# A change to a kernel

A Trainium2 kernel in raw Bass. Each change is traced through the code before it is run; then its result is given, and at the end why.

## The inputs

From the reference program:

~~~python
D_MODEL = 1024
BATCH = 1
SEQ = 512
DEPTH = 2
CTX_LEN = 256
GRID_W = 64
N_EVEN = (DEPTH + 1) // 2
N_ODD = DEPTH // 2
EPS = 1e-6
D_FOURIER = D_MODEL // 2
N_FOURIER_GROUPS = 4
FOURIER_GROUP_DIM = D_FOURIER // N_FOURIER_GROUPS
D_HYENA = D_MODEL // 2
HYENA_EMB_DIM = 33
HYENA_BANDS = (HYENA_EMB_DIM - 1) // 2
HYENA_FILTER_WIDTH = 64
HYENA_TARGET = 1e-2
HYENA_FAST_DECAY_PCT = 0.3
HYENA_SLOW_DECAY_PCT = 1.5
HYENA_MIN_DECAY = math.log(HYENA_TARGET) / HYENA_FAST_DECAY_PCT
HYENA_MAX_DECAY = math.log(HYENA_TARGET) / HYENA_SLOW_DECAY_PCT
MLA_HEADS = 16
Q_LORA_RANK = 256
KV_LORA_RANK = 128
QK_NOPE_DIM = 64
QK_ROPE_DIM = 32
V_HEAD_DIM = 64
QK_HEAD_DIM = QK_NOPE_DIM + QK_ROPE_DIM
ROPE_THETA = 10000.0
Q_BLOCK = 128
D_FF = 2816
N_MEM = 256
DA_HEADS = 4
DA_HEAD_DIM = 64
DA_V_DIM = 2 * DA_HEAD_DIM
DA_WIDTH = DA_HEADS * DA_V_DIM
HG_HEADS = 4
HG_DK = 128
HG_DV = 128
HG_WIDTH = HG_HEADS * HG_DV
HG_CHUNK = 64
HG_MIN_FORGET = 1e-20
MX_HEADS = 4
CONV_W = 3
def setup_inputs(seed=0):
    out = dict(first_inputs(seed))
    for name, value in second_inputs(seed + 1).items():
        if name != "x":
            out[name + "_2"] = value
    return out
def setup_inputs(seed=0):
    import zlib
    import numpy as np
    out = dict(_drawn_inputs(seed))
    spreads = {}
    factors = {'ctx': 3.252,
     'norm1': 7.996,
     'norm2': 33.733,
     'b_mod': 3.244,
     'ffn_conv_b': 64.0,
     'hy_conv_b': 8.0,
     'hy_filt_b1': 8.0,
     'hy_filt_b2': 8.0,
     'hy_filt_b3': 8.0,
     'hy_freq': 8.0,
     'mla_q_a_norm': 63.108,
     'mla_kv_a_norm': 64.0,
     'mla_q_norm': 58.258,
     'mla_k_norm': 64.0,
     'da_lambda_2': 3.129,
     'da_norm_g_2': 33.149,
     'hg_lb_fwd_2': 8.0,
     'hg_lb_bwd_2': 8.0,
     'hg_norm_g_2': 29.293,
     'conv_b_2': 6.651,
     'mem_2': 4.727,
     'w_mem_kv_2': 4.661}
    for name, (base, spread) in spreads.items():
        noise = np.random.default_rng([zlib.crc32(name.encode()), seed]).standard_normal(out[name].shape)
        drawn = base * np.exp(spread * noise) if base else spread * noise
        out[name] = __import__('jax').numpy.asarray(drawn.astype(out[name].dtype))
    for name, factor in factors.items():
        out[name] = (out[name] * factor).astype(out[name].dtype)
    return out
~~~

## The kernel

This version passes the check below. Parts that the changes do not touch are left out, as marked.

~~~python
import math
from contextlib import ExitStack
from functools import partial
from itertools import chain, count
import numpy as np
import concourse.bass as bass
from concourse import mybir
ALU = mybir.AluOpType
ACT = mybir.ActivationFunctionType
AX = mybir.AxisListType.X
F32 = mybir.dt.float32
F32R = mybir.dt.float32r
# ... lines 13 to 24 left out
SPLITS = 3
# ... lines 26 to 28 left out
PCOLS = {}
# ... lines 30 to 36 left out
    PCOLS[_n] = _at
    _at += _w
NP = _at
ROWS = {"mla_q_norm": 0, "mla_k_norm": 96, "da_norm_g_2": 192, "hg_norm_g_2": 448, "da_lambda_2": 704}
NROW = 1216
# ... lines 42 to 45 left out
    def up(self, *key):
        self.n += 1
        if key:
            assert Steps.counted or key not in self.value, key
            self.value[key] = self.n
        return self.sem, 1
    def at(self, *key):
        if not Steps.counted:
            return self.sem, self.value.get(key, 0)
        return self.sem, self.value[key]
    def now(self):
        return self.sem, self.n
# ... lines 58 to 73 left out
        self.turn, self.holder, self.kept = list(range(8)), [None] * 8, set()
# ... lines 75 to 88 left out
    def take(self, *key):
        b = next(x for x in self.turn if x not in self.kept)
        self.turn.remove(b)
        self.turn.append(b)
        self.former[key], self.holder[b] = self.holder[b], key
        self.place[key] = b
        return b
# ... lines 96 to 104 left out
        up = steps.up(*name)
        self.empty[key] = (steps.sem, steps.n)
        return up
    def free(self, *key):
        before = self.former[key]
        if before is None:
            return None, 0
        return self.empty[before] if Steps.counted else (None, 0)
class Nothing:
    def __getattr__(self, name):
        return self
    def __call__(self, *args, **kw):
        return self
# ... lines 118 to 120 left out
    def wait_ge(self, sem, value):
        if value > self.met.get(id(sem), 0):
            self.met[id(sem)] = value
            self.e.wait_ge(sem, value)
# ... lines 125 to 144 left out
class Ring:
# ... lines 146 to 151 left out
    def raw(self, src, n, parts=128):
        if self.n == len(self.order):
            self.order.append((src, parts, n))
        self.n += 1
        return self.n - 1
# ... lines 157 to 161 left out
    def next(self):
        self.p += 1
        self.ask(self.p + SPLITS)
        return self.p - 1
    def here(self, name):
        at = self.beside.setdefault(self.n, [])
        if name not in at:
            at.append(name)
    def ap(self, r):
        src, parts, n = self.order[r]
        return self.tile[0:parts, r % SLOTS, 0:n]
    def landed(self, r):
        return self.sems[r % SLOTS], 16 * (r // SLOTS + 1)
    def frees(self, r, steps, *name):
        up = steps.up(*name)
        self.freed[r] = (steps.sem, steps.n)
        return up
# ... lines 179 to 182 left out
        self.high, self.low = high, low
# ... lines 184 to 187 left out
        self.key, self.units = key, units
        self.last, self.kt = units[-1][0], units[-1][2]
class Linear:
    def __init__(self, ring, name):
        self.ring, self.name, self.groups = ring, name, []
    def group(self, key, srcs):
        units = []
# ... lines 195 to 199 left out
    def rows(self, src, n0, n1, kt, per=8, k0=0, kind="n"):
# ... lines 201 to 205 left out
    def crossed(self, src, n, kt, per):
        units = [[] for _ in range(n)]
# ... lines 208 to 213 left out
def last_of(gen):
    for _ in gen:
        pass
def program(nc, dr, out):
    ctx = ExitStack()
    with ctx:
# ... lines 220 to 225 left out
        ringt = sb("ring", [128, SLOTS, SLOT])
        pv = sb("pv", [128, NP])
        rows = sb("rows", [128, NROW])
        mods = [sb("mod0", [128, 48, 2]), sb("mod1", [128, 48, 2])]
# ... lines 230 to 233 left out
        ident = sb("ident", [128, 128])
        ones = sb("ones", [128, 128])
        masks = sb("masks", [128, 5 * 128], U8)
        T = sb("T", [128, NT, 512])
        WH = sb("WH", [128, SPLITS, SLOT], F32R)
        WL = sb("WL", [128, SPLITS, SLOT], F32R)
# ... lines 240 to 246 left out
        bank = Banks()
        ring = Ring(ringt, [sem(f"ring{i}_landed") for i in range(SLOTS)])
        works = {}
        for w_ in ("split", "mod", "norm", "lin", "filt", "four", "hyena", "ffn", "mla", "att", "turn", "da", "mem",
                   "hgrn", "start"):
            works[w_] = Work(sem, w_)
        split, mod, nm, lin, filt, four = (works[x] for x in ("split", "mod", "norm", "lin", "filt", "four"))
# ... lines 254 to 260 stand in the diff
        def col(name, i, parts=128):
            return pv[0:parts, PCOLS[name] + i:PCOLS[name] + i + 1]
        def buf(off, *dims):
            n = 1
            for d in dims:
                n *= d
            assert off + n <= ARENA, (off, n)
            a = AR[:, off:off + n]
            if len(dims) == 2:
                a = a.rearrange("p (a b) -> p a b", a=dims[0])
            elif len(dims) == 3:
                a = a.rearrange("p (a b c) -> p a b c", a=dims[0], b=dims[1])
            return a
# ... lines 274 to 297 left out
        L_ffn0 = ffn_plan("ffn0", "ffn_w_up", "ffn_w_down", 0, 2)
# ... lines 299 to 318 left out
        def rest_v(dve, p):
            n, r = ring.splits[p][1], ring.place.get(p, 0)
            dve.wait_ge(*split.a.at("high", p))
            dve.tensor_tensor(WL[:, p % SPLITS, 0:n], ring.ap(r), WH[:, p % SPLITS, 0:n],
                              ALU.subtract).then_inc(*ring.frees(r, split.v, "low", p))
        def cast_to(act, upto):
            while ring.cast <= min(upto, len(ring.splits) - 1):
# ... lines 326 to 329 left out
                act.wait_ge(*ring.landed(r))
                if p >= SPLITS:
                    act.wait_ge(*split.pe.at("used", p - SPLITS))
                act.copy(WH[:, p % SPLITS, 0:n], ring.ap(r)).then_inc(*split.a.up("high", p))
        def rest_to(pool, upto):
            while ring.rest <= min(upto, len(ring.splits) - 1):
# ... lines 336 to 341 left out
                pool.wait_ge(*split.a.at("high", p))
                pool.tensor_tensor(WL[:, p % SPLITS, 0:n], ring.ap(r), WH[:, p % SPLITS, 0:n],
                                   ALU.subtract).then_inc(*ring.frees(r, split.g, "low", p))
        def pair_pe(pe, L, ins, pair):
            last_of(pair_pieces_pe(pe, L, ins, pair))
        def pair_pieces_pe(pe, L, ins, pair):
# ... lines 348 to 353 left out
            for k in range(pair[0].kt):
# ... lines 355 to 365 left out
                for g, streams, bs, p in opened:
                    for i, (get, N, ready) in enumerate(streams):
                        pe.wait_ge(*ready.low(k))
# ... lines 369 to 372 left out
        def unit_pe(pe, L, g, unit, streams, bs, order=None):
# ... lines 374 to 377 left out
            for k in order:
                c = slice((k - k0) * 128, (k - k0) * 128 + 128)
                high, low = WH[:, p % SPLITS, c], WL[:, p % SPLITS, c]
# ... lines 381 to 393 left out
        def unit_pieces_pe(pe, L, g, stream, b):
            (p, k0, k1), = g.units
            get, N, ready = stream
            assert ring.next() == p
            pe.wait_ge(*split.g.at("low", p))
# ... lines 399 to 425 left out
        def token_tiles_pe(pe, L, g, ready):
            bs = [bank.take(L.name, g.key, t) for t in range(4)]
            bank.kept.update(bs)
            for p, k0, k1 in g.units:
                assert ring.next() == p
                pe.wait_ge(*low_done(p))
                for k in range(k0, k1):
                    c = slice((k - k0) * 512, (k - k0) * 512 + 512)
                    high, low = WH[:, p % SPLITS, c], WL[:, p % SPLITS, c]
# ... lines 435 to 437 left out
                    for t in range(4):
# ... lines 439 to 441 left out
                        pe.matmul(PS[bs[t]][:, :], xh[:, tt], high, k == 0, False)
                        pe.matmul(PS[bs[t]][:, :], xh[:, tt], low, False, False)
                        m = pe.matmul(PS[bs[t]][:, :], xl[:, tt], high, False, k == 7)
                    if k == k1 - 1:
                        m.then_inc(*split.pe.up("used", p))
                    if k == 7:
                        bank.kept.difference_update(bs)
# ... lines 449 to 455 stand in the diff
            b = bank.take_in("mod", "mod", c) if "mod" in bank.pools else bank.take("mod", c)
            pe.wait_ge(*bank.free("mod", c))
            for q in range(4):
                r = ring.raw(dr["w_mod"][c // 12][c % 12][q], 1024)
                pe.wait_ge(*ring.landed(r))
                for j in range(2):
                    k = 2 * q + j
                    o = PS[b][32 * (k % 4):32 * (k % 4) + 32, :]
                    m = pe.matmul(o, cs[:, k, :], ring.ap(r)[:, j * 512:j * 512 + 512], k < 4, k >= 4)
                m.then_inc(*ring.frees(r, mod.pe, "row", c, q))
                yield
        def rows_pe(pe, c):
            last_of(row_pieces_pe(pe, c))
        def turned_pe(pe, c, b, at):
            pe.wait_ge(*mod.a.at("row", c))
            for j in range(4):
                o = PS[b][:, at + 2 * j:at + 2 * j + 2]
                m = pe.matmul(o, row_of(c)[:, j * 128:j * 128 + 128], pick[:, 0:2], True, True)
            m.then_inc(*mod.pe.up("turned", c))
        def row_a(act, c):
            act.wait_ge(*mod.pe.at("row", c, 3))
            i = PLACE[c]
            if i >= 2:
                act.wait_ge(*mod.pe.at("turned", next(x for x in PLACE if PLACE[x] == i - 2)))
            act.copy(row_of(c), ps("mod", c)[:, :]).then_inc(*bank.emptied(("mod", c), mod.a, "row", c))
        def added_v(dve, key, c, n):
            i, f = c // 12, c % 12
            at = PCOLS["b_mod"] + 48 * i + 4 * f
            dve.wait_ge(*mod.pe.at("turned", c + n - 1))
            dve.tensor_tensor(mods[i][:, 4 * f:4 * f + 4 * n, :],
                              ps(*key)[:, 0:8 * n].rearrange("p (a b) -> p a b", b=2),
                              pv[:, at:at + 4 * n].unsqueeze(2).to_broadcast([128, 4 * n, 2]),
                              ALU.add).then_inc(*bank.emptied(key, mod.v, "added", c))
        MIXER_CHUNKS = (None, 4, 5, 6, None, None, None, 7, 8, 9)
        def adaln_pe(pe, chunks, apart=False):
# ... lines 491 to 495 left out
            pe.wait_ge(*mod.a.at("cond"))
            pe.wait_ge(*mod.v.at("pick"))
# ... lines 498 to 507 left out
        def adaln_a(act, chunks):
            for c in chunks:
                if c is not None:
                    row_a(act, c)
                yield
        def adaln_v(dve, chunks):
            before = None
            for c in chunks:
                if before is not None:
                    added_v(dve, ("mod_t", before), before, 1)
# ... lines 518 to 555 stand in the diff
            for c in range(c0, c0 + n):
                turned_pe(pe, c, b, 8 * (c - c0))
        def some_a(act, c0, n, waits=()):
            for done in waits:
                act.wait_ge(*done)
            for c in range(c0, c0 + n):
# ... lines 562 to 570 stand in the diff
                                         ALU.add, ALU.mult).then_inc(*nm.v.up())
        def first_sums_a(act, name, src, N, r):
            for k in range(8):
                if k >= 4:
# ... lines 575 to 610 left out
                pool.tensor_copy(T[:, acc, 0:N], src).then_inc(*nm.g.up("add", name, k))
            else:
                pool.wait_ge(*nm.g.at("add", name, k - 1))
                pool.tensor_tensor(T[:, acc, 0:N], T[:, acc, 0:N], src, ALU.add).then_inc(*nm.g.up("add", name, k))
# ... lines 615 to 619 left out
        def whole_pe(pe, name, N, at, shared=None):
# ... lines 621 to 655 left out
        def parts_v(dve, name, sts, inplace=False):
            items = part_items(sts)
            nst = len(sts)
            def low(j):
# ... lines 660 to 684 left out
        def parts_a(act, name, sts, inplace=False):
# ... lines 686 to 709 left out
        def parts_done(name, sts, s, inplace=False):
            return Parts(lambda k: nm.a.at("high", name, k * len(sts) + s),
                         lambda k: (nm.g if in_pool(sts, k, s, inplace) else nm.v).at("low", name, k * len(sts) + s))
# ... lines 713 to 892 left out
        def in_pe(pe, beside):
            sts = mod_streams("n0", 0, 0, "norm1")
            linear_pe(pe, L_in, lambda g: [(halves[s], (S, SC)[s], parts_done("n0", sts, s)) for s in range(2)], beside,
                      front=2)
# ... lines 897 to 938 left out
        UF, UM, VF, VM, PF, PM_ = (T[:, x, :] for x in (2, 3, 4, 5, 0, 1))
# ... lines 940 to 1138 left out
        def product_v(dve, i, side):
            parts = ((spec[i][:, 0, :], spec[i][:, 2, :], PF, UF, VF), (spec[i][:, 1, :], spec[i][:, 3, :], PM_, UM, VM))
# ... lines 1141 to 1324 left out
                    dve.tensor_tensor(lo, y_of(k, s), hi, ALU.subtract).then_inc(*trn.v.up("low", k, s))
# ... lines 1326 to 1332 left out
                    pool.tensor_tensor(lo, y_of(k, s), hi, ALU.subtract).then_inc(*trn.g.up("low", k, s))
# ... lines 1334 to 1347 left out
        def ffn_pe(pe, L, ready, beside=None):
            def ins(g):
                if g.key[0] == "up":
                    return [(halves[s], (S, SC)[s], ready(s)) for s in range(L.nst)]
                o = L.bounds[g.key[0]]
                return [(lambda k, s=s: hidden(L, o + k, s), (S, SC)[s],
                         lambda k, s=s: [fw.v.at("low", L.name, o + k, s)]) for s in range(L.nst)]
            linear_pe(pe, L, ins, beside, front=2)
        def ffn_a(act, L, cw, cb, val_conv, down_a, end=lambda: None, beside=iter(())):
            slots = 8 if L.nst == 2 else 12
            for x, g in enumerate(L.groups):
# ... lines 1359 to 1366 left out
                if val == 0 or val_conv:
                    for s in range(L.nst):
                        N = (S, SC)[s]
                        d = T[:, 2 + n % 2, 0:N] if val else gate_tile(L, n, s, val_conv)
                        back = 2 if L.nst == 2 or val_conv else 4
# ... lines 1372 to 1431 left out
        def ffn1_v(dve, L, beside=iter(())):
            def down(dve, L, g):
                residual_v(dve, L, g, g.key[1], 5, L.i, L.nst)
            ffn_v(dve, L, lambda j, n: col("ffn_conv_w", 66 * L.i + 22 * j + n), False, down, beside)
        def ffn1_a(act, L, sums, beside=iter(())):
            def down(act, L, g):
                if is_final(L, g):
                    residual_a(act, L, g, g.key[1], sums)
            ffn_a(act, L, lambda j, n: col("ffn_conv_w", 66 * L.i + 22 * j + n),
                  lambda n: col("ffn_conv_b", 22 * L.i + n), False, down, beside=beside)
# ... lines 1442 to 1595 left out
        def heads_pe(pe, n):
# ... lines 1597 to 1647 left out
                    copy(dst(n % 2), ps("turn", n, h, x)[0:96, 0:len(ts) * 128]).then_inc(
                        *bank.emptied(("turn", n, h, x), W))
        def heads_a(act, n):
            for t in range(4):
                act.wait_ge(*mla.pe.at("q", n, t))
                if n:
                    act.wait_ge(*mla.pe.at("turn", n - 1, 3, 2))
                act.copy(qtok[:, t, :], ps("q", n, t)[:, 0:384]).then_inc(*bank.emptied(("q", n, t), mla.a, "q", n, t))
                if t % 2:
                    yield
            for _ in range(2):
                yield
            act.wait_ge(*mla.v.at("small"))
            if n >= 2:
                act.wait_ge(*att.pe.at("values", 4 * n - 5))
            for t in range(6):
                act.wait_ge(*mla.pe.at("kv", n, t))
                kv = ps("kv", n, t)[:, :].rearrange("p (h c) -> p h c", h=4)
                act.activation(ktok[:, t, :].rearrange("p (h c) -> p h c", h=4)[:, :, 0:64], kv[:, :, 0:64], ACT.Identity,
                               scale=rkv[:, t:t + 1]).then_inc(*mla.a.up())
                act.activation(VT[n % 2][:, t, :].rearrange("p (h c) -> p h c", h=4), kv[:, :, 64:128], ACT.Identity,
                               scale=rkv[:, t:t + 1]).then_inc(*bank.emptied(("kv", n, t), mla.a, "kv", n, t))
                if t % 2:
                    yield
            for _ in range(3):
                yield
            if n == 0:
                for h in range(4):
                    act.wait_ge(*mla.pe.at("turn", 0, h, 0))
                    act.copy(turns(h)[0][2](0), ps("turn", 0, h, 0)[0:96, :]).then_inc(
                        *bank.emptied(("turn", 0, h, 0), mla.a))
            yield
            for h in range(4):
                heads_evict(act, act.copy, mla.a, n, h, 1)
                mla.a.mark("made", n, h)
                yield
# ... lines 1684 to 1690 left out
        def heads_g(pool, n):
            for step in range(15):
                if step in (1, 2, 5, 6, 7):
                    square_g(pool, n, step - 1 if step < 3 else step - 3)
                yield
# ... lines 1696 to 1726 left out
        def heads_v(dve, n):
            yield
            yield
            mean_v(dve, n, 0)
            yield
            mean_v(dve, n, 1)
            query_v(dve, n, 0)
            yield
            query_v(dve, n, 1)
            query_factors_v(dve, n)
            yield
            rope_v(dve, qtok.rearrange("p t (h c) -> p t h c", h=4), 4, 64)
            mla.v.mark("queries", n)
            yield
            mean_v(dve, n, 2)
            yield
            mean_v(dve, n, 3)
            yield
            mean_v(dve, n, 4)
            key_factors_v(dve, n)
            yield
            key_v(dve, n, 2)
            key_v(dve, n, 3)
            yield
            key_v(dve, n, 4)
            mla.v.mark("heads", n)
            yield
            for h in range(4):
                heads_evict(dve, dve.tensor_copy, mla.v, n, h, 0)
                mla.v.mark("made", n, h)
                yield
# ... lines 1758 to 1766 left out
        def lat_scores_pe(pe, i, j):
            n, h, t = item(i)
            c0, c1 = CUTS[j]
            pe.wait_ge(*mla.v.at("made", n, h))
            pe.wait_ge(*mla.a.at("made", n, h))
            b = bank.take_in(f"scores{j}", "ls", i, j)
            pe.wait_ge(*bank.free("ls", i, j))
            pe.matmul(PS[b][:, 0:c1 - c0], QT[n % 2][0:96, h, t * 128:t * 128 + 128], KT[n % 2][0:96, h, c0:c1], True,
                      True).then_inc(*att.pe.up("scores", i, j))
# ... lines 1776 to 1786 left out
        def lat_exp_a(act, i):
            s8 = sums(i)
            act.wait_ge(*att.v.at("max", i))
            if i >= 3:
                act.wait_ge(*att.pe.at("turn", i - 3, 1))
            for j, (c0, c1) in reversed(tuple(enumerate(CUTS))):
                act.activation(Pb[i % 3][:, c0:c1], ps("ls", i, j)[:, 0:c1 - c0], ACT.Exp, bias=s8[:, 2:3],
                               scale=factor(rq, i), accum_out=s8[:, 3 + j:4 + j]).then_inc(
# ... lines 1795 to 1801 left out
        def lat_scale_g(pool, i):
            pool.wait_ge(*att.v.at("sum", i))
            pool.wait_ge(*att.a.at("exp", i, 0))
            pool.tensor_tensor(Pb[i % 3], Pb[i % 3], sums(i)[:, 5:6].to_broadcast([128, 768]), ALU.mult).then_inc(
                *att.g.up("scaled", i))
        def lat_turn_pe(pe, i):
            for x in range(2):
# ... lines 1809 to 1813 left out
                m.then_inc(*att.pe.up("turn", i, x))
        def lat_turn_a(act, i):
            n, h, t = item(i)
            if i >= 8:
                act.wait_ge(*att.pe.at("values", i // 4 - 2))
            for x in range(2):
                act.wait_ge(*att.pe.at("turn", i, x))
                k = 4 - 2 * x
                act.copy(PT[h % 2][:, 4 * x:4 * x + k, t * 128:t * 128 + 128],
                         ps("lt", i, x)[:, 0:128 * k].rearrange("p (a b) -> p a b", a=k)).then_inc(
                    *bank.emptied(("lt", i, x), att.a, "turned", i, x))
        def lat_values_pe(pe, v, part):
# ... lines 1826 to 1838 left out
            if part == 2:
                m.then_inc(*att.pe.up("values", v))
        def lat_values_a(act, v, part):
# ... lines 1842 to 1844 left out
            act.wait_ge(*att.pe.at("values", v))
            if q < 6:
                act.copy(OT[:, q, :], ps("lv", q)[:, :]).then_inc(*bank.emptied(("lv", q), att.a, "values", q))
            else:
                act.copy(mixed(q)[0], ps("lv", q)[:, :]).then_inc(*trn.a.up("o", q))
        def lat_high_a(act, k):
            act.wait_ge(*att.a.at("values", k))
            act.wait_ge(*mla.pe.at("turn", 3, 3, 2))
            act.wait_ge(*att.pe.at("values", 11))
            act.copy(mixed(k)[0], OT[:, k, :]).then_inc(*trn.a.up("o", k))
        def lat_low_v(dve, k):
            dve.wait_ge(*trn.a.at("o", k))
            if k < 6:
                dve.tensor_tensor(mixed(k)[1], OT[:, k, :], mixed(k)[0], ALU.subtract).then_inc(*trn.v.up("o", k))
# ... lines 1859 to 1869 stand in the diff
                if i < 64 and i % 16 == 0:
                    last_of(beside)
                    beside = heads(i // 16 + 1) if i < 48 else iter(())
                if i < 64:
                    front(i)
                if 0 <= i - 3 < 64:
                    turn(i - 3)
                if i < 65:
                    back(i)
                if i >= 7:
                    values(*divmod(i - 7, 4))
                if i % 16 >= 1:
# ... lines 1882 to 1914 stand in the diff
                bank.claim("scores1", 1)
            def back(i):
                if i < 64:
                    lat_scores_pe(pe, i, 1)
            out = pair_pieces_pe(pe, L_o, lambda g: [(mixed, S, Parts(lambda k: trn.a.at("o", k), lambda k: trn.v.at("o", k)))], L_o.groups[:2])
            def values(v, part):
                if (v, part) == (14, 0):
                    bank.release("scores0")
                    bank.release("scores1")
                if v >= 14 and part == 0:
                    next(out)
# ... lines 1926 to 1932 stand in the diff
        def latent_v(dve):
            def back(i):
                if i < 64:
# ... lines 1936 to 1938 left out
            def values(v, part):
                if part == 3 and v in (13, 15):
                    lat_low_v(dve, v // 2)
# ... lines 1942 to 1948 stand in the diff
                    lat_exp_a(act, i)
# ... lines 1950 to 1963 stand in the diff
        def mla_out_a(act):
            for g in L_o.groups:
                cast_to(act, g.last + 2)
# ... lines 1967 to 2002 left out
        def exp_a(act, A, i):
            s8, o = A.stats(i), 0
            act.wait_ge(*att.v.at("max", A.name, i))
            if i >= 2:
                act.wait_ge(*att.pe.at("turn", A.name, i - 2, 0 if A.nk <= 4 else 1))
            for j, kap in enumerate(A.keys(i)):
                n = kap.shape[1]
                act.activation(A.P[:, i % 2, o:o + n], ps("s", A.name, i, j)[:, 0:n], ACT.Exp, bias=s8[:, 2:3],
                               scale=A.scale, accum_out=s8[:, 3 + j:4 + j]).then_inc(
                    *bank.emptied(("s", A.name, i, j), att.a, "exp", A.name, i, j))
                o += n
        def turn_pe(pe, A, i):
            for x in range(0, A.nk, 4):
# ... lines 2016 to 2021 left out
                m.then_inc(*att.pe.up("turn", A.name, i, x // 4))
        def turn_a(act, A, i):
            act.wait_ge(*att.pe.at("turn", A.name, i, 0))
            if i >= 2:
                act.wait_ge(*att.pe.at("values", A.name, i - 2))
# ... lines 2027 to 2029 left out
        def turn_v(dve, A, i):
            if A.nk > 4:
                dve.wait_ge(*att.pe.at("turn", A.name, i, 1))
                if i >= 2:
                    dve.wait_ge(*att.pe.at("values", A.name, i - 2))
                dve.tensor_copy(A.PT[:, i % 2, 512:A.nk * 128], ps("t", A.name, i, 1)[:, 0:A.nk * 128 - 512]).then_inc(
                    *bank.emptied(("t", A.name, i, 1), att.v, "turn", A.name, i))
        def values_pe(pe, A, i):
            b = bank.take("v", A.name, i)
            pe.wait_ge(*bank.free("v", A.name, i))
            pe.wait_ge(*att.a.at("turn", A.name, i))
            if A.nk > 4:
                pe.wait_ge(*att.v.at("turn", A.name, i))
# ... lines 2043 to 2045 left out
            m.then_inc(*att.pe.up("values", A.name, i))
# ... lines 2047 to 2185 left out
        def da_a(act, l, stage, i):
            s8 = st[:, (i % 4) * 8:(i % 4) * 8 + 8]
            if stage == 1:
# ... lines 2189 to 2193 left out
                for d, Pc in ((0, P0), (1, P1)):
                    act.activation(Pc[:, i % 3, :], ps("ds", l, i, d)[:, :], ACT.Exp, bias=s8[:, 2 + d:3 + d], scale=0.125,
                                   accum_out=s8[:, 4 + d:5 + d]).then_inc(
# ... lines 2197 to 2284 left out
        def memory(run, beside, stages=(3, 2, 1, 0)):
# ... lines 2286 to 2481 left out
        def level_pe(pe, l, lev, h):
# ... lines 2483 to 2493 left out
            for j in range(4):
# ... lines 2495 to 2497 left out
                else:
                    back = j % 2
# ... lines 2500 to 2542 left out
        def level_a(act, l, lev, h):
# ... lines 2544 to 2555 left out
            parts = [(at, at + half) for at in range(0, 128, 2 * half)]
# ... lines 2557 to 2730 left out
        def tensor(pe):
            pe.wait_ge(*lds["ident"])
# ... lines 2733 to 2740 left out
            last_of(side)
            ring.ask(SPLITS)
            ring.here("inputs")
            in_pe(pe, filter_pe(pe))
            side = adaln_pe(pe, MIXER_CHUNKS, True)
# ... lines 2746 to 2752 stand in the diff
            mla_out_pe(pe)
            ring.here("mem0")
            sts = mod_streams("n3", 1, 3, "norm2")[0:1]
            ffn_pe(pe, L_ffn1, lambda s: parts_done("n3", sts, s))
            ln_pe(pe, ln_in, lin.v.at("res", L_ffn1.name, L_ffn1.groups[-1].key, 0))
            mem_keys_pe(pe, 0, lambda: whole_pe(pe, ln_in.name, S, 0))
            for l in range(2):
                ready = parts_done(ins_of[l].name, [ins_of[l]], 0, True)
# ... lines 2761 to 2788 left out
        def vector(dve):
            dve.wait_ge(*lds["pv"])
            dve.wait_ge(*lds["ident"])
            dve.tensor_reduce(pick[:, :], ident[:, :].rearrange("p (g s) -> p s g", g=4), AX,
                              ALU.add).then_inc(*mod.v.up("pick"))
            dve.wait_ge(*lds["masks"])
            dve.tensor_copy(masks[:, :], buf(20480, 640).bitcast(I32)).then_inc(*st0.v.up("masks"))
# ... lines 2796 to 2799 left out
            last_of(adaln_v(dve, range(0, 4)))
            scales_v(dve, 0, "norm1", 1)
            parts_v(dve, "n0", sts)
            in_v(dve, filter_v(dve))
            lin.v.mark("in end")
            dve.wait_ge(*filt.a.at("sine", "sin"))
            side = adaln_v(dve, MIXER_CHUNKS)
            mixer_v(dve, side)
# ... lines 2808 to 2820 stand in the diff
            for l in range(2):
                tok_v(dve, l)
                diff(lambda stage, i: da_v(dve, l, stage, i), iter(()), (1, 2), PIECES[l])
                A = mem_attention(l)
                memory(lambda stage, i: (Nothing(), exp_v, turn_v, values_v)[stage](dve, A, i), da_norm_v(dve, l),
                       (1, 3))
                recur_in_v(dve, l)
                none_ = Nothing()
# ... lines 2829 to 2842 left out
        def scalar(act):
            act.wait_ge(*lds["pv"])
            act.wait_ge(*st0.g.at("zero"))
            act.activation(cs[:, :, 0], pv[:, PCOLS["c"]:PCOLS["c"] + 8], ACT.Silu).then_inc(*mod.a.up())
            act.activation(cs[:, :, 1], pv[:, PCOLS["c_ctx"]:PCOLS["c_ctx"] + 8], ACT.Silu).then_inc(*mod.a.up("cond"))
            act.wait_ge(*lds["x"])
            first_sums_a(act, "n0x", lambda k: X[:, k, :], S, 0)
            act.wait_ge(*lds["cx"])
# ... lines 2851 to 2860 left out
            last_of(side)
            parts_a(act, "n0", sts)
            cast_to(act, SPLITS - 1)
            in_a(act, filter_a(act))
            lin.a.mark("in end")
            side = adaln_a(act, MIXER_CHUNKS)
# ... lines 2867 to 2873 stand in the diff
            mla_out_a(act)
            norm_a(act, "n3", mod_streams("n3", 1, 3, "norm2")[0:1], 22, 2)
            last_ffn_a(act, L_ffn1, ln_in, lambda j, n: col("ffn_conv_w", 66 + 22 * j + n),
                       lambda n: col("ffn_conv_b", 22 + n), False)
# ... lines 2878 to 2896 left out
        def gpsimd(pool):
# ... lines 2898 to 2913 left out
            for l in range(2):
# ... lines 2915 to 2919 left out
                none_ = Nothing()
# ... lines 2921 to 2923 left out
        def sync(sp):
            sp.dma_start(pv[:, :], dr["pv"]).then_inc(*lds["pv"])
            sp.dma_start(ident[:, :], dr["ident"]).then_inc(*lds["ident"])
            sp.dma_start(X[:, :, :], dr["xT"]).then_inc(*lds["x"])
            sp.dma_start(CX[:, :, :], dr["ctxT"]).then_inc(*lds["cx"])
            sp.dma_start(buf(20480, 640).bitcast(I32), dr["masks"]).then_inc(*lds["masks"])
            for r in range(len(ring.order) + 1):
                for name in ring.beside.get(r, ()):
                    if name == "inputs":
                        sp.dma_start(rows[:, :], dr["rows"]).then_inc(*lds["rows"])
                        sp.dma_start(sm[:, 64:68].bitcast(I32), dr["pos"]).then_inc(*lds["pos"])
                        sp.dma_start(sm[:, 68:76], dr["invf2"]).then_inc(*lds["invf"])
# ... lines 2936 to 2944 stand in the diff
                    else:
                        sp.wait_ge(*trn.pe.at("mix", 0, 11))
                        sp.dma_start(CX[:, :, :], dr["memT"]).then_inc(*lds["mem1"])
                if r < len(ring.order):
                    src, parts, n = ring.order[r]
                    if r >= SLOTS:
                        sp.wait_ge(*ring.freed[r - SLOTS])
                    sp.dma_start(ring.ap(r), src).then_inc(ring.landed(r)[0], 16)
            for k in range(0, 8, 2):
                sp.wait_ge(*nm.a.at("last", k + 1))
                sp.dma_start(out[:, k:k + 2, :], X[:, k:k + 2, :]).then_inc(s_out, 16)
            sp.wait_ge(s_out, 64)
# ... lines 2957 to 2969 left out
        def _(eng):
# ... lines 2971 to 2974 left out
        def _(eng):
            tensor(TensorE(eng))
        @block.vector
        def _(eng):
            vector(VectorE(eng))
        @block.scalar
        def _(eng):
            scalar(ScalarE(eng))
        @block.gpsimd
        def _(eng):
            gpsimd(GpSimdE(eng))
def constants():
# ... lines 2987 to 2997 left out
    for L in (S, SC):
        pos = np.arange(L, dtype=np.float32)
# ... lines 3000 to 3027 left out
    masks = m.transpose(1, 0, 2).reshape(128, 5 * 128)
# ... lines 3029 to 3031 left out
def kernel(**inputs):
# ... lines 3033 to 3052 left out
    for n in PCOLS:
        if n == "filt":
            z = _np.zeros((64,), _np.float32)
            cols = [a["hy_freq"][0], a["hy_filt_b1"][0], a["hy_filt_b2"][0], a["hy_filt_b3"][0]]
            pvs.append(_np.stack([_np.concatenate([v, z]) for v in cols], 1))
        else:
            pvs.append(feat(a[n].reshape(-1)))
    arr = dict(constants())
    arr["pv"] = _np.concatenate(pvs, 1)
    arr["rows"] = _np.tile(_np.concatenate([a[n].reshape(-1) for n in ROWS])[None, :], (128, 1))
    arr["xT"] = tok_t(a["x"][0])
    arr["ctxT"] = tok_t(a["ctx"][0])
# ... lines 3065 to 3072 stand in the diff
    fw[:, 64:128] = a["hy_filt_w2"][0]
    fw[:, 128:192] = a["hy_filt_w3"][0]
    arr["filt_w"] = fw
    arr["hy_w4"] = a["hy_filt_w4"][0]
    arr["fh_w_in"] = tiled(a["fh_w_in"][0])
    arr["fh_w_out"] = tiled(a["fh_w_out"][0])
# ... lines 3079 to 3098 left out
    arrays, dr = {}, {}
    for name, v in arr.items():
        v = _np.ascontiguousarray(v)
        arrays[f"in_{name}"] = v
        dr[name] = nc.dram_tensor(f"in_{name}", v.shape, _mybir.dt.from_np(v.dtype), kind="ExternalInput").ap()
# ... lines 3104 to 3108 left out
~~~

## The check

Each version is built for the chip and then run in the instruction-level simulator with its race detector on. The run must end, and the outputs must be finite and agree with the reference within bounds. A version can fail by a data race, a semaphore race, a deadlock, NaN or inf, wrong values, a read of memory that it has not written, or a refusal by the build. The simulator fills memory that was never written with NaN and refuses most reads of bytes that still belong to an earlier tile.

## Change 1, to the kernel above

~~~diff
--- before.py
+++ after.py
@@ -254,7 +254,7 @@
         hy, fw, mla, att, trn, da, mem, hg, st0 = (works[x] for x in ("hyena", "ffn", "mla", "att", "turn", "da", "mem",
                                                                      "hgrn", "start"))
         lds = {}
-        for x in ("pv", "ident", "x", "cx", "rows", "masks", "pos", "invf", "z", "fw", "rope", "cond", "mem0", "mem1"):
+        for x in ("pv", "ident", "x", "cx", "rows", "masks", "pos", "invf", "z", "fw", "rope", "cond in", "cond late", "mem0", "mem1"):
             lds[x] = (sem(f"{x}_landed"), 16)
         def ps(*key):
             return PS[bank.place[key]]
@@ -449,7 +449,7 @@
                     yield
         def token_pe(pe, L, g, ready):
             last_of(token_tiles_pe(pe, L, g, ready))
-        PLACE = {c: i for i, c in enumerate((*range(0, 12), 16, 17, *range(19, 24)))}
+        PLACE = {c: i for i, c in enumerate((*range(0, 12), 16, 17, 22, 23))}
         def row_of(c):
             return T[:, 6 + PLACE[c] % 2, :]
         def row_pieces_pe(pe, c):
@@ -518,38 +518,60 @@
                 before = c
                 yield
             added_v(dve, ("mod_t", before), before, 1)
-        COLUMNS = [(c, j) for c in (12, 13, 14, 15, 18) for j in range(4)]
+        COLUMNS = {"ffn0": [(c, j) for c in (12, 13, 14, 15, 18, 19, 20, 21) for j in range(4)]}
+        COLUMN_ROWS = [u for x in ("in", "out", "ffn0") for u in COLUMNS.get(x, ())]
         LAG = 3
-        cond = buf(24576, 2, 1024)
+        cond = {"in": T[:, 2:6, :].rearrange("p a b -> p (a b)").rearrange("p (a b) -> p a b", a=2),
+                "late": buf(24576, 2, 1024)}
         columns = {}
-        def columns_pe():
-            ring.here("cond")
-            yield
-            for c, j in COLUMNS:
-                columns[c, j] = ring.raw(dr["w_mod_columns"][COLUMNS.index((c, j))], 1024)
+        def columns_pe(part, skip, per):
+            for _ in range(skip):
                 yield
-        def columns_a(act):
-            yield
-            act.wait_ge(*lds["cond"])
-            act.activation(cond, cond, ACT.Silu).then_inc(*mod.a.up("cond rows"))
-        def columns_v(dve):
-            for _ in range(LAG):
+            units = COLUMNS[part]
+            for x in range(0, len(units), per):
+                for c, j in units[x:x + per]:
+                    columns[c, j] = ring.raw(dr["w_mod_columns"][COLUMN_ROWS.index((c, j))], 1024)
                 yield
-            dve.wait_ge(*mod.a.at("cond rows"))
-            for c, j in COLUMNS:
-                r = columns.get((c, j), 0)
-                dve.wait_ge(*ring.landed(r))
-                for s in range(2 if c < 16 else 1):
-                    dve.wait_ge(*mod.v.now())
-                    m = dve.scalar_tensor_tensor(T[:, 4:6, :].rearrange("p a b -> p (a b)"), ring.ap(r), 1.0, cond[:, s, :],
-                                                 ALU.mult, ALU.mult, accum_out=mods[1][:, 4 * (c - 12) + j, s:s + 1])
-                    m.then_inc(*(mod.v.up() if c < 16 and s == 0 else ring.frees(r, mod.v)))
+        def asked_pe(name, skip):
+            for _ in range(skip):
+                yield
+            ring.here("cond " + name)
+            while True:
+                yield
+        def cond_a(act, name, skip):
+            for _ in range(skip):
+                yield
+            act.wait_ge(*lds["cond " + name])
+            act.activation(cond[name], cond[name], ACT.Silu).then_inc(*mod.a.up("cond rows", name))
+        def columns_v(dve, part, name, junk, skip, per):
+            for _ in range(skip):
+                yield
+            dve.wait_ge(*mod.a.at("cond rows", name))
+            units = COLUMNS[part]
+            for x in range(0, len(units), per):
+                for c, j in units[x:x + per]:
+                    r = columns.get((c, j), 0)
+                    dve.wait_ge(*ring.landed(r))
+                    last = c < 16
+                    for s in range(1 + last):
+                        dve.wait_ge(*mod.v.now())
+                        m = dve.scalar_tensor_tensor(T[:, junk:junk + 2, :].rearrange("p a b -> p (a b)"), ring.ap(r), 1.0,
+                                                     cond[name][:, s, :], ALU.mult, ALU.mult,
+                                                     accum_out=mods[c // 12][:, 4 * (c % 12) + j, s:s + 1])
+                        m.then_inc(*(ring.frees(r, mod.v) if s == last else mod.v.up()))
                 yield
             dve.wait_ge(*mod.v.now())
-            for at, n, s in ((0, 16, 2), (24, 4, 1)):
-                o = mods[1][:, at:at + n, 0:s]
-                b = PCOLS["b_mod"] + 48 + at
-                dve.tensor_tensor(o, o, pv[:, b:b + n].unsqueeze(2).to_broadcast([128, n, s]), ALU.add).then_inc(*mod.v.up())
+            for c in dict.fromkeys(c for c, j in units):
+                n = 2 if c < 16 else 1
+                o = mods[c // 12][:, 4 * (c % 12):4 * (c % 12) + 4, 0:n]
+                b = PCOLS["b_mod"] + 4 * c
+                dve.tensor_tensor(o, o, pv[:, b:b + 4].unsqueeze(2).to_broadcast([128, 4, n]), ALU.add).then_inc(*mod.v.up())
+            dve.wait_ge(*mod.v.now())
+        def beside_each(*parts):
+            while True:
+                for x in parts:
+                    next(x, None)
+                yield
         def turned_in_pe(pe, c0, n):
             b = bank.take("mod_n", c0)
             pe.wait_ge(*bank.free("mod_n", c0))
@@ -562,9 +584,9 @@
                 row_a(act, c)
         def some_v(dve, c0, n):
             added_v(dve, ("mod_n", c0), c0, n)
-        def scales_v(dve, i, name, part):
+        def scales_v(dve, i, name, part, n=2):
             dve.wait_ge(*mod.v.now())
-            for s in range(2):
+            for s in range(n):
                 d = sm[:, 80 + 8 * s:88 + 8 * s]
                 dve.scalar_tensor_tensor(d, mods[i][:, part * 8:part * 8 + 8, s], 1.0,
                                          pv[:, PCOLS[name] + 8 * i:PCOLS[name] + 8 * i + 8],
@@ -1859,11 +1881,8 @@
             else:
                 dve.tensor_tensor(mixed(k)[1], ps("lv", k)[:, :], mixed(k)[0], ALU.subtract).then_inc(
                     *bank.emptied(("lv", k), trn.v, "o", k))
-        def latent(heads, last_mod, front, turn, back, values, high, banks=lambda: None):
-            for x, _ in enumerate(heads(0)):
-                if x in (7, 9, 10):
-                    next(last_mod, None)
-            last_of(last_mod)
+        def latent(heads, front, turn, back, values, high, banks=lambda: None):
+            last_of(heads(0))
             banks()
             beside = iter(())
             for i in range(71):
@@ -1882,33 +1901,6 @@
                     next(beside, None)
                 if 55 <= i < 62:
                     high(i - 55)
-        def latent_mods_pe(pe):
-            rows_pe(pe, 19)
-            rows_pe(pe, 20)
-            yield
-            b = bank.take("mod_n", 19)
-            pe.wait_ge(*bank.free("mod_n", 19))
-            turned_pe(pe, 19, b, 0)
-            last = row_pieces_pe(pe, 21)
-            next(last)
-            next(last)
-            yield
-            last_of(last)
-            turned_pe(pe, 20, b, 8)
-            turned_pe(pe, 21, b, 16)
-            yield
-        def latent_mods_v(dve):
-            yield
-            yield
-            some_v(dve, 19, 3)
-            yield
-        def latent_mods_a(act):
-            row_a(act, 19)
-            row_a(act, 20)
-            yield
-            yield
-            row_a(act, 21)
-            yield
         def latent_pe(pe):
             def banks():
                 bank.claim("scores0", 2)
@@ -1926,7 +1918,7 @@
                     bank.kept.update(bank.place[L_o.name, g.key, 0] for g in L_o.groups[:2])
                 if v < 16 and part < 3:
                     lat_values_pe(pe, v, part)
-            latent(lambda n: heads_pe(pe, n), latent_mods_pe(pe), lambda i: lat_scores_pe(pe, i, 0),
+            latent(lambda n: heads_pe(pe, n), lambda i: lat_scores_pe(pe, i, 0),
                    lambda i: lat_turn_pe(pe, i), back, values, Nothing(), banks)
             bank.kept.clear()
             last_of(out)
@@ -1942,7 +1934,7 @@
             def high(k):
                 if k:
                     lat_low_v(dve, k - 1)
-            latent(lambda n: heads_v(dve, n), latent_mods_v(dve), Nothing(), Nothing(), back, values, high)
+            latent(lambda n: heads_v(dve, n), Nothing(), Nothing(), back, values, high)
         def latent_a(act):
             def back(i):
                 if i < 64:
@@ -1950,14 +1942,14 @@
             def high(k):
                 if k < 6:
                     lat_high_a(act, k)
-            latent(lambda n: heads_a(act, n), latent_mods_a(act), Nothing(), lambda i: lat_turn_a(act, i), back,
+            latent(lambda n: heads_a(act, n), Nothing(), lambda i: lat_turn_a(act, i), back,
                    lambda v, part: lat_values_a(act, v, part), high)
         def latent_g(pool):
             none_ = Nothing()
             def back(i):
                 if i:
                     lat_scale_g(pool, i - 1)
-            latent(lambda n: heads_g(pool, n), iter(()), none_, none_, back, none_, none_)
+            latent(lambda n: heads_g(pool, n), none_, none_, back, none_, none_)
         def mla_out_pe(pe):
             linear_pe(pe, L_o, lambda g: [(mixed, S, Parts(lambda k: trn.a.at("o", k), lambda k: trn.v.at("o", k)))], groups=L_o.groups[2:])
             norm_pe(pe, ["n3x"], 22)
@@ -2746,7 +2738,7 @@
             mixer_pe(pe, side)
             out_pe(pe)
             sts = mod_streams("n1", 0, 3, "norm2")
-            ffn_pe(pe, L_ffn0, lambda s: parts_done("n1", sts, s), columns_pe())
+            ffn_pe(pe, L_ffn0, lambda s: parts_done("n1", sts, s), beside_each(asked_pe("late", 0), columns_pe("ffn0", 1, 1)))
             norm_pe(pe, ["n2x", "n2c"], 16)
             low_rank_pe(pe)
             latent_pe(pe)
@@ -2808,13 +2800,13 @@
             out_v(dve)
             scales_v(dve, 0, "norm2", 4)
             norm_v(dve, "n1", mod_streams("n1", 0, 3, "norm2"), 10, 2)
-            ffn1_v(dve, L_ffn0, columns_v(dve))
+            ffn1_v(dve, L_ffn0, columns_v(dve, "ffn0", "late", 4, LAG, 1))
             scales_v(dve, 1, "norm1", 1)
             norm_v(dve, "n2", mod_streams("n2", 1, 0, "norm1"), 16, 2)
             low_rank_v(dve)
             latent_v(dve)
             mla_out_v(dve)
-            scales_v(dve, 1, "norm2", 4)
+            scales_v(dve, 1, "norm2", 4, 1)
             norm_v(dve, "n3", mod_streams("n3", 1, 3, "norm2")[0:1], 22, 2)
             ffn1_v(dve, L_ffn1)
             ln_v(dve, ln_in)
@@ -2867,7 +2859,7 @@
             mixer_a(act, side)
             out_a(act)
             norm_a(act, "n1", mod_streams("n1", 0, 3, "norm2"), 10, 2)
-            ffn1_a(act, L_ffn0, ["n2x", "n2c"], columns_a(act))
+            ffn1_a(act, L_ffn0, ["n2x", "n2c"], cond_a(act, "late", 1))
             norm_a(act, "n2", mod_streams("n2", 1, 0, "norm1"), 16, 2)
             low_rank_a(act)
             latent_a(act)
@@ -2936,9 +2928,14 @@
                         sp.dma_start(zin[0:33, :], dr["zT"]).then_inc(*lds["z"])
                         sp.dma_start(wf[0:64, :], dr["filt_w"]).then_inc(*lds["fw"])
                         sp.dma_start(tabs, dr["rope1f"].rearrange("p (a b) -> p a b", a=4)).then_inc(*lds["rope"])
-                    elif name == "cond":
+                    elif name == "cond in":
+                        sp.wait_ge(*nm.a.at("high", "n0", 15))
+                        sp.wait_ge(*nm.v.at("low", "n0", 14))
+                        sp.wait_ge(*nm.g.at("low", "n0", 15))
+                        sp.dma_start(cond["in"], dr["cond"].rearrange("p (a b) -> p a b", a=2)).then_inc(*lds["cond in"])
+                    elif name == "cond late":
                         sp.wait_ge(*hy.v.at("Y", 2))
-                        sp.dma_start(cond, dr["cond"].rearrange("p (a b) -> p a b", a=2)).then_inc(*lds["cond"])
+                        sp.dma_start(cond["late"], dr["cond"].rearrange("p (a b) -> p a b", a=2)).then_inc(*lds["cond late"])
                     elif name == "mem0":
                         sp.wait_ge(*att.pe.at("values", 15))
                         sp.dma_start(CX[:, :, :], dr["memT"]).then_inc(*lds["mem0"])
@@ -3065,8 +3062,8 @@
     arr["memT"] = tok_t(a["mem_2"][0])
     arr["pos"] = a["positions_2"][0].reshape(4, 128).T
     arr["w_mod"] = chunked(a["w_mod"])
-    arr["w_mod_columns"] = _np.stack([a["w_mod"][1][:, (c - 12) * 512 + 128 * j:(c - 12) * 512 + 128 * j + 128].T
-                                      for c in (12, 13, 14, 15, 18) for j in range(4)])
+    arr["w_mod_columns"] = _np.stack([a["w_mod"][c // 12][:, c % 12 * 512 + 128 * j:c % 12 * 512 + 128 * j + 128].T
+                                      for c in (12, 13, 14, 15, 18, 19, 20, 21) for j in range(4)])
     arr["cond"] = _np.tile(_np.concatenate([a["c"].reshape(-1), a["c_ctx"].reshape(-1)])[None, :], (128, 1))
     fw = _np.zeros((64, 192), _np.float32)
     fw[:33, 0:64] = a["hy_filt_w1"][0]
~~~

### Trace

1. The hunks, in order.
 - `lds`: "cond" becomes "cond in" and "cond late", one semaphore more.
 - `PLACE` drops 19, 20 and 21, so `row_of` for 22 and 23 moves between `T[:,6,:]` and `T[:,7,:]`.
 - The column code: 8 chunks instead of 5, new or rewritten generators (`asked_pe`, `cond_a`, `columns_v`, `beside_each`), `cond` as a dict.
 - `scales_v` takes `n`.
 - `latent` loses `last_mod` and the three `latent_mods_*`; its callers follow.
 - `ffn_pe`, `ffn1_v`, `ffn1_a` get the new generators; "norm2" of layer 1 uses `n=1`.
 - `sync` gets two names; the host array `w_mod_columns` grows from 20 to 32 blocks.

2. `lds` and `sync`. No printed line calls `asked_pe("in", ...)` or `cond_a` with "in", and `COLUMNS` has only "ffn0". The branch "cond in" is therefore not shown to be entered, and nobody waits for its semaphore. "cond late" keeps the source, the target `buf(24576, 2, 1024)` and the wait `hy.v.at("Y", 2)`. The `T[:, 2:6, :]` view is 4*512 = 2048 elements, split as 2 by 1024, so the expression is well formed.

3. Does the DMA request still precede the use? On trip 1 `beside_each` runs `asked_pe`, which calls `ring.here("cond late")`, and `columns_pe` spends its skip of 1. On trip 2 unit 0 (12,0) is put on the ring. Trip 17 puts (18,0), trip 33 the last, (21,3). The old generator also called `here` on trip 1 and `raw` from trip 2, so the head of the sequence is unchanged. `cond_a` yields once and on its second trip waits for `lds["cond late"]`, runs Silu and increments `("cond rows","late")`; the vector engine waits for that same key. The order closes.

4. Vector trips: skip 3, then (12,0) on trip 4, (21,3) on trip 35, the bias adds on trip 36. For c=12, `last` is True: s runs over 0, 1 and s=1 equals True, so `ring.frees` falls on the second read. For c=18, `last` is False: s runs over 0 alone and 0 equals False, so the only read frees the slot. Each r is freed exactly once, after its last read, and `dve.wait_ge(*ring.landed(r))` precedes it.

5. Indices. c=12 writes `mods[1]` columns 0 to 3; c=19 writes 28 to 31; c=21 writes 36 to 39. `b = PCOLS["b_mod"] + 4*c` gives 48+28 for c=19, equal to the old `48*i + 4*f`. On the host `c % 12 * 512 + 128 * j` gives 9*512 for c=21, and `COLUMN_ROWS.index((21,3))` is 31 of 32. Values agree. The bias add follows `mod.v.now()`, which includes the last accumulation. The Trainium skill says a same-engine read after write on the vector engine needs a semaphore; that wait supplies it, and one more wait follows the adds.

6. Is stream 1 of chunks 19 to 21 read without being written? Only s=0 is now written in columns 28 to 39, where `added_v` wrote both. The old `scales_v(dve, 1, "norm2", 4)` would read columns 32 to 39 at s=1, NaN in the simulator. The call now passes `n=1`, so only s=0 is read. The other printed user is `mod_streams("n3", 1, 3, "norm2")[0:1]`, which keeps stream 0. Part 2 (16, 17) and part 5 (22, 23) still use the row path with both streams. This closes.

7. `PLACE`: 16→12, 17→13, 22→14, 23→15. `row_a(22)` writes `T[:,6,:]` after `turned` of 16; `row_a(23)` writes `T[:,7,:]` after `turned` of 17. Row 6 was last a modulation row for 16, row 7 for 17, so each wait names the right former reader. `norm_pe(pe, ["n2x","n2c"], 16)` precedes `norm_pe(pe, ["n3x"], 22)`, which suggests that 16 and 17 turn first, so no backward wait appears. Both rows were already written by the pair 22, 23, merely swapped.

8. Removed block in `latent`. Gone are the `mod.pe` row waits, the `mod_n` bank of 19, and `added_v` on 19. `last_of(heads(0))` still drives every engine through its whole generator, then `banks()`. Bank rotation shifts, but each `take` carries its own `free` wait. The ring keeps consistent numbering because `order` is rebuilt from the PE calls. No printed line asks `turned` or `added` for 19 to 21 afterwards.

9. Can the longer column run collide? It uses `T[:,4:6,:]` as junk and `cond["late"]` through vector trip 36 instead of 24. The printed `ffn_a` has `T[:, 2 + n % 2]`, tiles 2 and 3, for values where `val_conv` is true, which `ffn1_a` does not pass for `L_ffn0`. `PCOLS` steps of 22 per conv part and two kinds per hidden tile suggest 44 up groups before the downs finish; at one trip per group trip 36 lies inside them, before the final sums. The advance rate in `linear_pe` and `ffn_v` is left out, so a slower rate would leave units unasked or push junk writes into the sums. The printed lines do not show that.

10. Does the endless `beside_each` hang the build? `while True` never ends, so `last_of(beside)` over it would loop for ever. `ffn_pe` only hands it to `linear_pe`, whose body is left out. No printed line drains it there; the printed `last_of(side)` concerns the adaln generators. No failure follows from the shown code.

11. Deadlock over ring slots: one raw unit per PE trip and one consumption per vector trip, lagging by two, is the same rate as before, for 12 more trips. The accumulation that frees a unit itself waits on the unit's landing and on the vector engine's own count, though the vector engine's stream ahead of it also waits for PE groups that come after the trip that put the unit on the ring. Nothing circular appears.

12. Weighing. The riskiest new access is the norm2 scale read of layer 1, where stream 1 is now unwritten; `for s in range(n)` with `n=1` closes it. Left over are the number of trips and the endless generator, both in left-out lines. The forecast is that the version passes.

Verdict before the run: it passes the check (chance of passing: 77 in 100).

### Result

The version passed the check. It also gave the right result on a Trainium2 chip.

## Why change 1 passed

A near version read memory that it had not written, or went out of bounds:

~~~text
RuntimeError: Attempt to read data for sbuf tensor mod1 (id: 12) accessed memory that's uninitialized
~~~

From that version to this one:

~~~diff
--- before.py
+++ after.py
@@ -585,7 +585,7 @@
         def some_v(dve, c0, n):
             added_v(dve, ("mod_n", c0), c0, n)
-        def scales_v(dve, i, name, part):
+        def scales_v(dve, i, name, part, n=2):
             dve.wait_ge(*mod.v.now())
-            for s in range(2):
+            for s in range(n):
                 d = sm[:, 80 + 8 * s:88 + 8 * s]
                 dve.scalar_tensor_tensor(d, mods[i][:, part * 8:part * 8 + 8, s], 1.0,
@@ -2807,5 +2807,5 @@
             latent_v(dve)
             mla_out_v(dve)
-            scales_v(dve, 1, "norm2", 4)
+            scales_v(dve, 1, "norm2", 4, 1)
             norm_v(dve, "n3", mod_streams("n3", 1, 3, "norm2")[0:1], 22, 2)
             ffn1_v(dve, L_ffn1)
~~~

The riskiest place is stream 1 of `mods[1]` for chunks 19, 20 and 21. Before the change `some_v(dve, 19, 3)` ran `added_v` on `mods[i][:, 4 * f:4 * f + 4 * n, :]`, which wrote columns 28 to 39 for both streams. The change removes that call and fills these columns in `columns_v`, where `last = c < 16` is False and `for s in range(1 + last)` runs s = 0 only. Columns 28 to 39 at s = 1 thus have no printed writer.

`scales_v` with part 4 reads `mods[i][:, part * 8:part * 8 + 8, s]`, columns 32 to 39. The call `scales_v(dve, 1, "norm2", 4, 1)` with `for s in range(n)` stops at s = 0, and `mod_streams("n3", 1, 3, "norm2")[0:1]` keeps the same stream.

The near version differs only there: it loops over `range(2)`. Its message names `mod1`, the tile `mods[1]`, and uninitialised memory. It names no instruction; the differing lines make the s = 1 read the cause. The rule that decides, that a vector-engine read of unwritten bytes of an SBUF tensor is refused, fits the message. The older kernel kept `range(2)` safely because `added_v` wrote both streams.

The trace in hindsight. The forecast was right. Step 6 decided it: it named the missing stream-1 writer, the columns 32 to 39 and the `n=1` argument that closes the read. Its words "NaN in the simulator" fit the fill of unwritten memory; in the near run the fault appeared as a RuntimeError on the read of `mod1` itself.

The trip counts (33 on the tensor engine, 36 against 24 on the vector engine), index 31 and the `PLACE` values recount correctly. Step 3 is off by one on (18,0): it is unit 16, and with unit 0 on trip 2 it is put on the ring on trip 18, not 17. Step 9 is off by one too: the junk writes and the reads of `cond["late"]` end on vector trip 35, against 23 before, and trip 36 holds only the bias adds. Neither slip changes the verdict.

Steps 9 and 10 rested on left-out lines, `linear_pe` and `ffn_v`; the 44 groups were an inference. Step 7 took the order of 16 and 17 from a suggestion, and step 8 the ring's numbering. The pass settles that the columns were filled in time and that the endless `beside_each` did not hang this build.

To carry over. When a writer is replaced by one that fills fewer streams of a tile, list every later reader of that tile and check that its loop range shrank to the streams still written.
